# A change to a kernel

A Trainium2 kernel in Tile. Each change is traced through the code before it is run; then its result is given, and at the end why.

## The inputs

From the reference program:

~~~python
D_MODEL = 1024
BATCH = 1
SEQ = 256
DEPTH = 2
EPS = 1e-6
HEAD_DIM = 64
ATTN_PATTERNS = ((128, 1), (512, 4), (2048, 16))
N_ATTN_GROUPS = 3
HEADS_PER_GROUP = 8
N_ATTN_HEADS = N_ATTN_GROUPS * HEADS_PER_GROUP
ATTN_WIDTH = N_ATTN_HEADS * HEAD_DIM
ATTN_OUT_WIDTH = HEADS_PER_GROUP * HEAD_DIM
ROPE_THETA = 10000.0
SSD_WIDTH = 2 * D_MODEL
SSD_HEAD_DIM = 64
SSD_HEADS = SSD_WIDTH // SSD_HEAD_DIM
SSD_GROUPS = 8
SSD_HEADS_PER_GROUP = SSD_HEADS // SSD_GROUPS
SSD_STATE = 128
SSD_CHUNK = 128
SSD_CONV = 4
SSD_XBC_WIDTH = SSD_WIDTH + 2 * SSD_GROUPS * SSD_STATE
LRU_BLOCKS = 16
LRU_BLOCK_WIDTH = 80
LRU_WIDTH = LRU_BLOCKS * LRU_BLOCK_WIDTH
LRU_CONV = 4
LRU_C = 8.0
N_BRANCHES = 3
IN_SPLITS = (ATTN_WIDTH, ATTN_WIDTH, ATTN_WIDTH, SSD_WIDTH, SSD_XBC_WIDTH, SSD_HEADS,
             LRU_WIDTH, LRU_WIDTH, N_BRANCHES * D_MODEL)
IN_COLS = sum(IN_SPLITS)
MOE_GROUPS = 4
EXPERTS_PER_GROUP = 8
N_EXPERTS = MOE_GROUPS * EXPERTS_PER_GROUP
TOP_K = 2
~~~

The reference program's inputs, by name, type and shape:

~~~text
x: float32 [1, 256, 1024]
c: float32 [1, 1024]
positions: int32 [1, 256]
ada_w: float32 [2, 1024, 6144]
ada_b: float32 [2, 6144]
norm1_g: float32 [2, 1024]
norm2_g: float32 [2, 1024]
w_in: float32 [2, 1024, 16416]
ssd_conv_w: float32 [2, 4, 4096]
ssd_conv_b: float32 [2, 4096]
ssd_dt_bias: float32 [2, 32]
ssd_a_log: float32 [2, 32]
ssd_d: float32 [2, 32]
ssd_norm_g: float32 [2, 2048]
lru_conv_w: float32 [2, 4, 1280]
lru_conv_b: float32 [2, 1280]
lru_w_r: float32 [2, 16, 80, 80]
lru_b_r: float32 [2, 1280]
lru_w_i: float32 [2, 16, 80, 80]
lru_b_i: float32 [2, 1280]
lru_lambda: float32 [2, 1280]
w_br_attn: float32 [2, 512, 1024]
w_br_ssd: float32 [2, 2048, 1024]
w_br_lru: float32 [2, 1280, 1024]
w_out: float32 [2, 1024, 1024]
router_wg: float32 [2, 1024, 4]
router_bg: float32 [2, 4]
router_we: float32 [2, 1024, 4, 8]
router_be: float32 [2, 4, 8]
exp_w_gate: float32 [2, 32, 1024, 512]
exp_w_up: float32 [2, 32, 1024, 512]
exp_w_down: float32 [2, 32, 512, 1024]
final_g: float32 [1024]
~~~

## The kernel

This version passes the check below. Parts that the changes do not touch are left out, as marked.

~~~python
import math
from collections import deque
from contextlib import ExitStack
import numpy as np
import concourse.bass as bass
import concourse.tile as tile
from concourse import mybir
F32 = mybir.dt.float32
F32R = mybir.dt.float32r
I32 = mybir.dt.int32
AF = mybir.ActivationFunctionType
OP = mybir.AluOpType
AX = mybir.AxisListType
DEPTH = 2
EPS = 1e-6
NEG = -1e30
CAP = 64
SSD_EVERY = 3
N_PAGES, N_HALF = 41, 10
DENSE, BRANCH, OUT, MOE, MOE_END = (4, 8), (99, 9), (99, 6), (99, 4), (99, 18)
Q0, K0, V0, Z0, X0, DT0, LG0, LX0, MG0 = 0, 1536, 3072, 4608, 6656, 10752, 10784, 12064, 13344
def _chunks():
    ch = []
    def put(kind, i, c0, n=512):
        ch.append((kind, i, [(c0, c0 + n)]))
    b0, c0 = X0 + 2048, X0 + 3072
    for s in range(2):
        put("B", s, b0 + 512 * s)
        put("C", s, c0 + 512 * s)
        put("X", 2 * s, X0 + 1024 * s)
        put("X", 2 * s + 1, X0 + 1024 * s + 512)
    for g in range(3):
        put("v", g, V0 + 512 * g)
    for hp in range(4):
        for kind, base in (("q", Q0), ("k", K0)):
            ch.append((kind, hp, [(base + (8 * g + 2 * hp + j) * 64 + 32 * e, base + (8 * g + 2 * hp + j) * 64 + 32 * e + 32)
                                  for e in range(2) for g in range(3) for j in range(2)]))
    for i in range(4):
        put("z", i, Z0 + 512 * i)
    for n in range(2):
        put("m", (n, 1), MG0 + 1024 + 512 * n)
    put("lx", 0, LX0)
    put("lx", 1, LX0 + 512)
    ch.append(("lxg", 0, [(LX0 + 1024, LX0 + 1280), (LG0, LG0 + 256)]))
    put("lg", 0, LG0 + 256)
    put("lg", 1, LG0 + 768)
    for b in (0, 2):
        for n in range(2):
            put("m", (n, b), MG0 + 1024 * b + 512 * n)
    return ch
CHUNKS = _chunks()
CHUNK_W = [sum(hi - lo for lo, hi in pieces) for _, _, pieces in CHUNKS]
CHUNK_AT = [1024 * sum(CHUNK_W[:i]) for i in range(len(CHUNKS) + 1)]
def _straddles(i):
    return 0 < i < 10 and (128 * i) % 80 != 0
LRU_B = [0]
for _i in range(10):
    LRU_B.append(LRU_B[-1] + (4 if _straddles(_i) else 2))
_COLS = {}
# ... lines 60 to 65 left out
NCOL = _nc
_CONST = {}
# ... lines 68 to 70 left out
    def put(name, a):
        off = sum(p.shape[1] for p in parts)
        _CONST[name] = (off, off + a.shape[1])
        parts.append(np.ascontiguousarray(a, dtype=np.float32))
    le = (i[:, None] <= i[None, :]).astype(np.float32)
# ... lines 76 to 97 left out
CONSTS = _consts()
def bc(ap, shape):
    return ap.to_broadcast(shape)
class Pages:
    def __init__(self, pool, n):
        self.pool, self.n, self.live, self.on_free = pool, n, 0, None
        self.peak = 0
    def get(self, shape, dtype, name):
        assert self.live < self.n, name
        self.live += 1
        self.peak = max(self.peak, self.live)
        return self.pool.tile(shape, dtype, name=name, tag="page")
    def free(self, n=1):
        self.live -= n
        if self.on_free:
            self.on_free()
class Ring:
    def __init__(self, nc, pages, loads):
        self.nc, self.pages, self.loads = nc, pages, deque(loads)
        self.ready = deque()
        self.reserve = 0
        self.ahead = 8
        pages.on_free = self.pump
        self.on = False
    def start(self):
        self.on = True
        self.pump()
    def pump(self):
        while self.on and self.loads and len(self.ready) < self.ahead and self.pages.live < self.pages.n - self.reserve:
            self.issue()
    def issue(self):
        shape, src = self.loads.popleft()
        t = self.pages.get(shape, F32, "w")
        self.nc.sync.dma_start(t, src)
        self.ready.append(t)
    def take(self):
        if not self.ready:
            self.issue()
        t = self.ready.popleft()
        self.pump()
        return t
class Side:
    def __init__(self):
        self.clock, self.threads = 0, []
    def add(self, gen):
        self.threads.append([self.clock, gen])
    def tick(self, most=3):
        self.clock += 1
        n = 0
        for t in list(self.threads):
            if n >= most:
                break
            if t[0] <= self.clock:
                n += 1
                try:
                    t[0] = self.clock + next(t[1])
                except StopIteration:
                    self.threads.remove(t)
    def drain(self, keep=0):
        while len(self.threads) > keep:
            self.tick(99)
def trunk(tc, a, out, dbg=None):
    nc = tc.nc
    ctx = ExitStack()
    with ctx:
        cpool = ctx.enter_context(tc.tile_pool(name="const", bufs=1))
        small = ctx.enter_context(tc.tile_pool(name="small", bufs=1))
        ppool = ctx.enter_context(tc.tile_pool(name="pages", bufs=N_PAGES))
        psum = ctx.enter_context(tc.tile_pool(name="ps", bufs=1, space=bass.MemoryType.PSUM))
        Trunk(tc, nc, a, out, cpool, small, ppool, psum, dbg).run()
class Trunk:
    def __init__(self, tc, nc, a, out, cpool, small, ppool, psum, dbg):
        self.tc, self.nc, self.a, self.out = tc, nc, a, out
        self.cpool, self.small, self.psum = cpool, small, psum
        self.dbg = dbg
        self.pages = Pages(ppool, N_PAGES)
        self.side = Side()
        self.nmain = 0
        self.nsplit = 0
    def dump(self, name, ap):
        if self.dbg and name in self.dbg:
            self.nc.gpsimd.dma_start(self.dbg[name], ap)
    def const(self, name):
        lo, hi = _CONST[name]
        return self.cn[:, lo:hi]
    def col(self, l, name):
        lo, hi = _COLS[name]
        return self.cols[l][:, lo:hi]
    def k(self, shape, name, bufs=2, dtype=F32):
        return self.small.tile(shape, dtype, name=name, tag=name, bufs=bufs)
    def half(self, shape, name, dtype=F32):
        return self.small.tile(shape, dtype, name=name, tag="half", bufs=N_HALF)
    def warm(self, f, after):
        t = self.k([128, 1], "warm", 1)
        self.act(t, after, f, scale=0.0)
    def pm(self):
        t = self.psum.tile([128, 512], F32, name="pm", tag="pm", bufs=4)
        return t
    def ps(self):
        t = self.psum.tile([128, 512], F32, name="pside", tag="pside", bufs=4)
        return t
    def mm(self, o, l, r, start=True, stop=True):
        self.nc.tensor.matmul(o, l, r, start=start, stop=stop, skip_group_check=True)
    def mm3(self, o, lh, ll, rh, rl, start, stop):
        self.mm(o, lh, rh, start, False)
        self.mm(o, lh, rl, False, False)
        self.mm(o, ll, rh, False, stop)
    def tr(self, o, i):
        self.nc.tensor.transpose(o, i, self.ident)
    def act(self, o, i, f, **kw):
        self.nc.scalar.activation(out=o, in_=i, func=f, **kw)
    def copy(self, o, i):
        self.nc.scalar.activation(out=o, in_=i, func=AF.Copy)
    def tt(self, o, x, y, op):
        self.nc.vector.tensor_tensor(out=o, in0=x, in1=y, op=op)
    def ts(self, o, x, s1, op0, s2=None, op1=None):
        if op1 is None:
            self.nc.vector.tensor_scalar(o, x, s1, None, op0=op0)
        else:
            self.nc.vector.tensor_scalar(o, x, s1, s2, op0=op0, op1=op1)
    def stt(self, o, x, s, y, op0, op1):
        self.nc.vector.scalar_tensor_tensor(out=o, in0=x, scalar=s, in1=y, op0=op0, op1=op1)
    def rmax(self, o, x):
        self.nc.vector.tensor_reduce(out=o, in_=x, axis=AX.X, op=OP.max)
    def rsum(self, o, x):
        self.nc.vector.tensor_reduce(out=o, in_=x, axis=AX.X, op=OP.add)
    def split_act(self, hi, lo, src, n=None):
        self.copy(hi, src)
        self.tt(lo, src, hi.bitcast(F32), OP.subtract)
    def run(self):
        nc, a = self.nc, self.a
        self.cn = self.cpool.tile([128, CONSTS.shape[1]], F32, name="cn")
        self.cols = [self.cpool.tile([128, NCOL], F32, name=f"cols{l}") for l in range(DEPTH)]
        self.rows = [self.cpool.tile([128, 100], F32, name=f"rows{l}") for l in range(DEPTH)]
        self.x = [self.pages.get([128, 1024], F32, f"x{b}") for b in range(2)]
        cT = self.cpool.tile([128, 8], F32, name="cT")
        pos = self.cpool.tile([128, 2], I32, name="pos")
# ... lines 235 to 238 left out
        nc.scalar.dma_start(self.cn, a["consts"])
        nc.gpsimd.dma_start(pos, a["positions"])
        nc.gpsimd.dma_start(self.rows[0], a["rows"][0])
        nc.gpsimd.dma_start(self.cols[1], a["cols"][1])
        nc.gpsimd.dma_start(self.rows[1], a["rows"][1])
        self.ident = self.const("ident")
        self.eps = self.cpool.tile([128, 1], F32, name="eps")
        nc.vector.memset(self.eps, EPS)
        self.ler = self.cpool.tile([128, 128], F32R, name="ler")
        self.gtr = self.cpool.tile([128, 128], F32R, name="gtr")
        self.acol = [self.cpool.tile([128, 32], F32, name=f"acol{l}") for l in range(DEPTH)]
        ca = self.k([128, 8], "ca", 1)
        self.act(ca, cT, AF.Silu)
        self.c32 = self.cpool.tile([128, 8, 32], F32, name="c32")
        nc.vector.tensor_copy(self.c32, bc(ca[:, :, None], [128, 8, 32]))
        jobs = self.jobs = [self.layer_jobs(l) for l in range(DEPTH)]
        loads = []
        for l in range(DEPTH):
            for phase in jobs[l]:
                for j in phase:
                    loads += j.loads
            loads += self.expert_loads(l)
        self.ring = Ring(nc, self.pages, loads)
        self.norm_claim(True)
        self.ring.reserve, self.ring.ahead = 6, 99
        self.ring.start()
        self.pos_in = pos
        for l in range(DEPTH):
            self.layer(l, jobs[l])
        self.final()
    def rope_tables(self, pos):
        nc = self.nc
        pf = self.k([128, 2], "pf", 1)
        nc.vector.tensor_copy(pf, pos)
        self.cos = self.cpool.tile([128, 2, 32], F32, name="cos")
        self.sin = self.cpool.tile([128, 2, 32], F32, name="sin")
        self.nsin = self.cpool.tile([128, 2, 32], F32, name="nsin")
        ang = self.k([128, 2, 32], "ang", 1)
        kk = self.k([128, 2, 32], "angk", 1)
        for b in range(2):
            self.ts(ang[:, b], self.const("freq"), pf[:, b:b + 1], OP.mult)
        big = 12582912.0
        self.ts(kk, ang, 1.0 / (2 * math.pi), OP.mult, big, OP.add)
        self.ts(kk, kk, big, OP.subtract)
        c1 = 6.28125
        c2 = 0.0019350051879882812
        c3 = 2 * math.pi - c1 - c2
        for c in (c1, c2, c3):
            self.stt(ang, kk, -c, ang, OP.mult, OP.add)
        self.ts(ang, ang, math.pi - 1e-6, OP.min, -(math.pi - 1e-6), OP.max)
        self.act(self.sin, ang, AF.Sin)
        self.stt(kk, ang, -1.0, ang, OP.mult, OP.max)
        self.ts(kk, kk, -1.0, OP.mult, math.pi / 2, OP.add)
        self.act(self.cos, kk, AF.Sin)
        self.ts(self.nsin, self.sin, -1.0, OP.mult)
    def ada_job(self, l, n, kind, i):
        return Job(self, "ada", [([128, 2, 512], self.a["ada_w"][l, n, q]) for q in range(4)], (l, n, kind, i))
    def ada_finish(self, job):
# ... lines 297 to 311 left out
        for t in range(4):
            self.mm(p[:, t:t + 1], co[:, t * 128:(t + 1) * 128], sel)
        o = self.acol[l][:, i:i + 4]
        bias = {0: "bsc1", 8: "bsh1", 16: "bsc2", 24: "bsh2"}[i - i % 8]
        b = self.col(l, bias)[:, i % 8:i % 8 + 4]
        self.tt(o, p[:, 0:4], b, OP.add)
        if i < 8 or 16 <= i < 24:
            g = self.col(l, "n1" if i < 8 else "n2")[:, i % 8:i % 8 + 4]
            self.stt(o, o, 1.0, g, OP.add, OP.mult)
    def rstd(self, o, ss, n):
        self.act(o, ss, AF.Sqrt, scale=1.0 / n, bias=self.eps)
        self.nc.vector.reciprocal(o, o)
    def norm(self, b, junk):
        ss = self.k([128, 2], "ss", 4)
        for n in range(2):
            sl = slice(512 * n, 512 * n + 512)
            self.act(junk[:, sl], self.x[b][:, sl], AF.Square, accum_out=ss[:, n:n + 1])
            if n == 0:
                self.ts(ss[:, 0:1], ss[:, 0:1], 1.0 / 1024, OP.mult, EPS, OP.add)
        r = self.k([128, 1], "rs", 4)
        self.act(r, ss[:, 1:2], AF.Sqrt, scale=1.0 / 1024, bias=ss[:, 0:1])
        self.nc.vector.reciprocal(r, r)
        return r
    def norm_claim(self, split):
        self.xn = [self.pages.get([128, 1024], F32, "xn") for b in range(2)]
        self.hT = [self.pages.get([128, 4, 256], F32, "hT") for h in range(2)]
        if split:
            self.hh = [self.pages.get([128, 4, 256], F32R, "hh") for h in range(2)]
            self.hl = [self.pages.get([128, 4, 256], F32R, "hl") for h in range(2)]
    def normed(self):
        for b in range(2):
            r = self.norm(b, self.xn[b])
            self.ts(self.xn[b], self.x[b], r, OP.mult)
        return r
    def norm_T(self, l, which, split, then=None):
        gs = self.acol[l][:, 16 * which:16 * which + 8]
        sh = self.acol[l][:, 16 * which + 8:16 * which + 16]
        for kp in range(4):
            p = self.ps().rearrange("p (k t) -> p k t", k=2)
            for k in range(2):
                kc = 2 * kp + k
                for b in range(2):
                    self.tr(p[:, k, b * 128:(b + 1) * 128], self.xn[b][:, kc * 128:(kc + 1) * 128])
            for k in range(2):
                kc = 2 * kp + k
                o = self.hT[kc // 4][:, kc % 4]
                if k:
                    self.act(o, p[:, k], AF.Identity, scale=gs[:, kc:kc + 1], bias=sh[:, kc:kc + 1])
                else:
                    self.ts(o, p[:, k], gs[:, kc:kc + 1], OP.mult, sh[:, kc:kc + 1], OP.add)
            if split:
                h, s = kp // 2, slice(2 * (kp % 2), 2 * (kp % 2) + 2)
                self.split_act(self.hh[h][:, s], self.hl[h][:, s], self.hT[h][:, s])
            if then:
                then(kp)
    def layer_jobs(self, l):
        a = self.a
        pre = []
        if l == 0:
            for i, n in ((0, 2), (4, 3), (8, 0), (12, 1)):
                pre.append(self.ada_job(0, n, "c", i))
        main = []
        extra = [self.ada_job(l, n, "c", i) for i, n in ((16, 8), (20, 9), (24, 6), (28, 7))]
        if l == 0:
            extra += [self.ada_job(1, n, "c", i) for i, n in ((0, 2), (4, 3), (8, 0), (12, 1))]
        gates = [self.ada_job(l, n, "g", i) for i, n in ((0, 4), (1, 5), (2, 10), (3, 11))]
        for ci, (kind, i, _) in enumerate(CHUNKS):
            w = CHUNK_W[ci]
            at = a["w_in"][l:l + 1, CHUNK_AT[ci]:CHUNK_AT[ci + 1]].rearrange("o (q p k n) -> (o q) p k n", q=4, p=128, k=2)
            main.append(Job(self, "tok" if kind in "qkvm" else "feat", [([128, 2, w], at[q]) for q in range(4)], (l, kind, i), w))
            if ci == 0:
                main.append(Job(self, "dt", [([128, 8, 32], a["w_dt"][l])], (l,)))
            if kind == "m":
                n, b = i
                lo, hi = {1: (0, 8), 0: (8, 10), 2: (10, 15)}[b]
                main.append(Job(self, "branch", [([128, 2, 512], a["w_br"][l, n, q]) for q in range(lo, hi)], (l, n, b)))
            if kind == "lg" and i == 1:
                main.append(Job(self, "lru", [([128, LRU_B[2 * q + 2] - LRU_B[2 * q], 128],
                                               a["lru_w"][l][:, LRU_B[2 * q]:LRU_B[2 * q + 2]]) for q in range(5)], (l,)))
            if ci >= 1 and extra:
                main.append(extra.pop(0))
            if kind in ("lx", "lxg", "lg") and gates:
                main.append(gates.pop(0))
        assert not extra and not gates
        loads = []
        for h in range(2):
            for n in range(2):
                loads += [([128, 2, 512], a["w_out"][l, n, 2 * h + q]) for q in range(2)]
        main.append(Job(self, "out", loads, (l,)))
        return [pre, main]
    def layer(self, l, phases):
        self.l = l
        if l == 0:
            self.gate = {}
            self.begin(phases[0])
            self.normed()
            self.rope_tables(self.pos_in)
            self.nc.vector.tensor_copy(self.ler, self.const("le"))
            self.nc.vector.tensor_copy(self.gtr, self.const("gt"))
            self.go_on()
            self.begin(phases[1])
        else:
            self.normed()
        self.layer_start(l)
        self.wr = self.k([128, 8, 36], "wr", 1)
        self.nc.gpsimd.dma_start(self.wr, self.a["w_router"][l])
        self.ring.ahead, self.ring.reserve = DENSE
        self.norm_T(l, 0, True)
        self.dump(f"hT{l}", self.hT[0])
        self.pages.free(4)
        self.go_on()
        self.dump(f"x1_{l}", self.x[0])
        self.moe(l)
        self.dump(f"x2_{l}", self.x[0])
    LEAD = 4
    def begin(self, jobs):
        self.seq = [(j, q) for j in jobs for q in range(len(j.loads))]
        self.split_to = 0
        self.prepare_to(self.LEAD)
    def prepare_to(self, n):
        while self.split_to < min(n, len(self.seq)):
            j, q = self.seq[self.split_to]
            j.prepare(q)
            self.split_to += 1
    def go_on(self):
        pend = None
        for i, (j, q) in enumerate(self.seq):
            if q == 0 and j.kind == "tok" and j.arg[1] == "m" and j.arg[2][1] != 1:
                self.ring.ahead, self.ring.reserve = BRANCH
            if j.kind == "out":
                self.ring.ahead, self.ring.reserve = OUT
                if q == 0:
                    self.norm_claim(False)
            self.prepare_to(i + self.LEAD + 1)
            j.product(q)
            if pend is not None:
                pend.finish()
                pend = None
            if q == len(j.loads) - 1:
                pend = j
            self.side.tick()
        if pend is not None:
            pend.finish()
        self.side.drain()
    def softplus(self, o, x, n):
        u = self.k([128, n], "sp_u", 1)
        s = self.k([128, n], "sp_s", 1)
        q = self.k([128, n], "sp_q", 1)
        p = self.k([128, n], "sp_p", 1)
        self.stt(u, x, -1.0, x, OP.mult, OP.max)
        self.act(u, u, AF.Exp, scale=-1.0)
        self.ts(s, u, 2.0, OP.add)
        self.nc.vector.reciprocal(s, s)
        self.tt(s, s, u, OP.mult)
        self.tt(q, s, s, OP.mult)
        self.ts(p, q, 1.0 / 17, OP.mult)
        for c in (15, 13, 11, 9, 7, 5, 3):
            self.stt(p, p, 1.0 / c, q, OP.add, OP.mult)
# ... lines 470 to 472 left out
    def layer_start(self, l):
        self.xbc, self.yT, self.merged, self.rot = {}, {}, {}, {}
        self.lx, self.lg, self.vt = {}, {}, {}
        self.attn_left = 4
        self.ssd_left = 8
        self.dt = None
    def dt_start(self, l, bank):
        t = self.half([128, 256], "dtT")
        self.copy(t, bank[:, 0:256])
        self.side.add(self.dt_part(l, t))
    def dt_part(self, l, dT):
# ... lines 484 to 488 left out
        rows = self.rows[l]
# ... lines 490 to 500 left out
        av = self.av = self.k([128, 2, 32], "av", 2)
# ... lines 502 to 507 left out
        p = self.ps()
        self.mm(p[:, 0:32], self.const("gt"), av[:, 0])
        self.dec = self.k([128, 32], "dec", 2)
        self.act(self.dec, p[:, 0:32], AF.Exp)
        self.dump(f"dt{l}", dt)
        self.dt = dt
    def chunk_done(self, job):
        l, kind, i = job.arg
        B = job.banks
        if kind in ("B", "C", "X"):
# ... lines 518 to 522 left out
            self.act(page, page, AF.Silu)
            self.xbc[kind, i] = page
            if kind == "X" and i % 2:
                s = i // 2
                self.side.add(self.ssd_groups(l, range(4 * s, 4 * s + 4)))
        elif kind in ("q", "k"):
            self.rot[kind, i] = [self.rope(B[b], b) for b in range(2)]
            if kind == "k":
                self.side.add(self.attn_pair(l, i))
        elif kind == "v":
            v = self.pages.get([128, 2, 512], F32, "v")
            for b in range(2):
                self.copy(v[:, b], B[b])
            self.vt[i] = v
        elif kind in ("lx", "lxg", "lg"):
            for t in range(4):
                src = B[t // 2][:, (t % 2) * 256:(t % 2) * 256 + 256]
                if kind == "lx" or (kind == "lxg" and t < 2):
                    ti = 4 * i + t if kind == "lx" else 8 + t
                    if ti % 4 == 0:
                        self.lx[ti // 4] = self.third(ti // 4, "lx")
                    self.conv(self.lx[ti // 4][:, ti % 4], src, self.col(l, "lcw")[:, ti * 4:ti * 4 + 4],
                              self.col(l, "lcb")[:, ti:ti + 1])
                else:
                    ti = t - 2 if kind == "lxg" else 2 + 4 * i + t
                    if ti % 4 == 0:
                        self.lg[ti // 4] = self.third(ti // 4, "lg")
                    self.copy(self.lg[ti // 4][:, ti % 4], src)
        elif kind == "z":
            z = self.pages.get([128, 4, 256], F32, "z")
            for t in range(2):
                self.copy(z[:, 2 * t:2 * t + 2], B[t])
            if i == 0:
                self.zT = ([], [])
# ... lines 557 to 563 left out
    def conv(self, o, src, w, b):
        self.act(o, src, AF.Identity, scale=w[:, 3:4], bias=b)
        for s in (1, 2, 3):
            self.stt(o[:, s:], src[:, :256 - s], w[:, 3 - s:4 - s], o[:, s:], OP.mult, OP.add)
    def rope(self, src, b):
        o = self.half([128, 6, 2, 32], "rot")
        t = self.half([128, 6, 2, 32], "rott")
        s4 = src[:, 0:384].rearrange("p (e h f) -> p e h f", e=2, h=6)
        self.tt(o.rearrange("p h e f -> p e h f"), s4, bc(self.cos[:, b][:, None, None, :], [128, 2, 6, 32]), OP.mult)
        self.tt(t[:, :, 0], s4[:, 1], bc(self.nsin[:, b][:, None, :], [128, 6, 32]), OP.mult)
        self.tt(t[:, :, 1], s4[:, 0], bc(self.sin[:, b][:, None, :], [128, 6, 32]), OP.mult)
        self.tt(o, o, t, OP.add)
        return o
    def attn_pair(self, l, hp):
        T = {}
# ... lines 579 to 600 left out
        for gs in ((0, 1), (2,)):
# ... lines 602 to 613 left out
        P = [[Pa[:, j], Pb[j]] for j in range(2)]
# ... lines 615 to 624 left out
        py = self.ps()
# ... lines 626 to 643 left out
        hi, lo = self.rot[0]
# ... lines 645 to 649 left out
    def ssd_groups(self, l, groups):
        yield 1
        while self.dt is None:
            yield 1
        for g in groups:
            self.ssd_group(l, g)
            yield SSD_EVERY
        self.pages.free(2)
    def ssd_group(self, l, g):
        Bt = self.xbc["B", g // 4][:, g % 4]
        Ct = self.xbc["C", g // 4][:, g % 4]
        X = self.xbc["X", g // 2]
        xo = 2 * (g % 2)
        hs = slice(4 * g, 4 * g + 4)
        le = bc(self.const("le")[:, None, :], [128, 4, 128])
        L = self.pages.get([128, 2, 4, 128], F32, "L")
        for c in range(2):
            R = self.pages.get([128, 2, 4, 128], F32R, "R")
# ... lines 668 to 683 left out
        D = self.pages.get([128, 1024], F32, "D")
        xd = D[:, 0:512].rearrange("p (c h d) -> p c h d", c=2, h=4)
        x0 = D[:, 512:768].rearrange("p (h d) -> p h d", h=4)
        E = D[:, 768:1024].rearrange("p (j t) -> p j t", j=2)
# ... lines 688 to 721 left out
        hi = self.pages.get([128, 4, 256], F32R, "yzh")
        lo = self.pages.get([128, 4, 256], F32R, "yzl")
# ... lines 724 to 742 left out
    def third(self, u, name, dtype=F32):
        return self.pages.get([128, 4, 256], dtype, name) if u < 2 else self.half([128, 2, 256], name, dtype)
# ... lines 745 to 748 left out
        def x(i):
            return self.lx[i // 4][:, i % 4]
        def done(i):
            p = self.lp.pop(i)
            r, ig = self.lr[i // 4][:, i % 4], self.li[i // 4][:, i % 4]
            self.act(r, p[:, 0], AF.Sigmoid, bias=self.col(l, "lbr")[:, i:i + 1])
            self.act(ig, p[:, 1], AF.Sigmoid, bias=self.col(l, "lbi")[:, i:i + 1])
            self.act(self.lt[i // 4][:, i % 4], r, AF.Tanh, scale=self.k8[:, 0, i:i + 1])
            self.tt(ig, ig, x(i), OP.mult)
# ... lines 758 to 805 left out
    def wait(self, b):
        while b not in self.yT:
            self.side.tick(99)
        return self.yT[b]
    def branch_done(self, job):
        l, n, b = job.arg
        B = job.banks
# ... lines 813 to 824 left out
        if b == 2:
# ... lines 826 to 828 left out
            for u in range(2):
                p = self.ps()
                for t in range(2):
                    for bb in range(2):
                        kc = 2 * u + t
                        self.tr(p[:, t * 256 + bb * 128:t * 256 + bb * 128 + 128], mg[:, bb, kc * 128:(kc + 1) * 128])
                p3 = p.rearrange("p (t f) -> p t f", t=2)
                self.split_act(hi[:, 2 * u:2 * u + 2], lo[:, 2 * u:2 * u + 2], p3)
            self.pages.free()
            self.yT[3 + n] = ([hi], [lo])
            if n == 1:
                self.warm(AF.Sqrt, mg[:, 1, 0:1])
                self.pages.free(4)
    def out_done(self, job):
        g = self.gate[job.arg[0], 0]
        for n in range(2):
            for b in range(2):
                t = self.half([128, 512], "ot")
                sl = slice(512 * n, 512 * n + 512)
                self.tt(t, job.banks[2 * n + b], g[:, sl], OP.mult)
                self.tt(self.x[b][:, sl], self.x[b][:, sl], t, OP.add)
        self.pages.free(5)
    def expert_loads(self, l):
        a, out = self.a, []
        for i in range(16):
            for w, nq in (("exp_g", 4), ("exp_u", 4), ("exp_d", 4)):
                for q in range(nq):
                    for e in (2 * i, 2 * i + 1):
                        out.append(([128, 2, 512], a[w][l, e, q]))
        return out
    def logits(self, bank, kp):
        for kc in (2 * kp, 2 * kp + 1):
            for b in range(2):
                self.mm(bank[:, b * 36:b * 36 + 36], self.hT[kc // 4][:, kc % 4, b * 128:(b + 1) * 128], self.wr[:, kc],
                        kc + b == 0, kc == 7)
    def route(self, l, bank):
        nc = self.nc
        lg = bank[:, 0:72].rearrange("p (b e) -> p b e", b=2)
        bias = self.rows[l][:, 64:100][:, None, :]
        gl = self.k([128, 2, 4], "rgl", 1)
        le = self.k([128, 2, 4, 8], "rle", 1)
        self.tt(gl, lg[:, :, 0:4], bc(bias[:, :, 0:4], [128, 2, 4]), OP.add)
        self.tt(le.rearrange("p b g e -> p b (g e)"), lg[:, :, 4:36], bc(bias[:, :, 4:36], [128, 2, 32]), OP.add)
        self.dump(f"lg{l}", le)
        le = le.rearrange("p b g e -> p (b g) e")
        m = self.k([128, 2, 1], "rm", 1)
        oh = self.k([128, 2, 4], "roh", 1)
        eg = self.k([128, 2, 4], "reg", 1)
        pg = self.k([128, 2, 1], "rpg", 1)
        m1 = self.k([128, 8, 1], "rm1", 1)
        m2 = self.k([128, 8, 1], "rm2", 1)
        o1 = self.k([128, 8, 8], "ro1", 1)
        o2 = self.k([128, 8, 8], "ro2", 1)
        lx = self.k([128, 8, 8], "rlx", 1)
        def first_max(o, x, mx, wts, r, n):
            t = self.k([128, r, 1], f"rfm{r}", 2)
            self.rmax(mx, x)
            yield
            self.tt(o, x, bc(mx, [128, r, n]), OP.is_equal)
            yield
            self.tt(o, o, bc(wts[:, None, :], [128, r, n]), OP.mult)
            yield
            self.rmax(t, o)
            yield
            self.tt(o, o, bc(t, [128, r, n]), OP.is_equal)
            yield
        def experts():
            yield from first_max(o1, le, m1, self.const("w8"), 8, 8)
            self.stt(lx, o1, -3e38, le, OP.mult, OP.add)
            yield
            yield from first_max(o2, lx, m2, self.const("w8"), 8, 8)
        def groups():
            yield from first_max(oh, gl, m, self.const("w4"), 2, 4)
            self.tt(eg, gl, bc(m, [128, 2, 4]), OP.subtract)
            yield
            self.act(eg, eg, AF.Exp)
            yield
            self.rsum(pg, eg)
            yield
# ... lines 908 to 913 left out
        A = self.k([128, 2, 4, 8], "rA", 1)
# ... lines 915 to 929 left out
        self.ts(w1, e4, 1.0, OP.add)
        self.tt(w1, w1, bc(pg, [128, 2, 4]), OP.mult)
        nc.vector.reciprocal(w1, w1)
        self.tt(w1, w1, oh, OP.mult)
        self.tt(w2, w1, e4, OP.mult)
        W = self.W = self.k([128, 2, 32], "rW", 1)
        r8 = lambda ap: bc(ap.rearrange("p b g -> p (b g)")[:, :, None], [128, 8, 8])
        self.tt(o1, o1, r8(w1), OP.mult)
        self.tt(o2, o2, r8(w2), OP.mult)
# ... lines 939 to 943 left out
        mf = self.k([128, 1], "rmf", 1)
        def rest():
            self.stt(self.wo, self.pos, float(CAP) + 0.5, W, OP.is_gt, OP.mult)
            self.rmax(mf, p2[:, 64:96])
            nc.vector.tensor_copy(self.most, mf)
        return rest
    def moe(self, l):
        nc, ring, pages = self.nc, self.ring, self.pages
        xn = self.xn
        self.warm(AF.Exp, self.normed())
        bank = self.pm()
        self.norm_T(l, 1, False, lambda kp: self.logits(bank, kp))
        rest = self.route(l, bank)
        pages.free(2)
        acol = self.acol[l]
        gs, sh = acol[:, 16:24], acol[:, 24:32]
        g2 = self.gate[l, 1]
        st = {}
        def gather(i):
            SS = self.half([128, 2, 2, 128], "S")
            S, Sw = SS[:, 0], SS[:, 1]
            at = [(b, e, slice(64 * e, 64 * e + 64), self.pos[:, b, 2 * i + e:2 * i + e + 1]) for b in range(2) for e in range(2)]
            for b, e, sl, pe in at:
                self.ts(S[:, b, sl], self.const("slot"), pe, OP.is_equal)
            for b, e, sl, pe in at:
                self.ts(Sw[:, b, sl], self.const("slot"), pe, OP.is_equal, self.W[:, b, 2 * i + e:2 * i + e + 1], OP.mult)
            xe = pages.get([128, 8, 128], F32, "xe")
            for h in range(2):
                p = self.ps().rearrange("p (k s) -> p k s", k=4)
                for k in range(4):
                    kc = 4 * h + k
                    for b in range(2):
                        self.mm(p[:, k], xn[b][:, kc * 128:(kc + 1) * 128], S[:, b], b == 0, b == 1)
                for k in range(4):
                    kc = 4 * h + k
                    if k % 2:
                        self.act(xe[:, kc], p[:, k], AF.Identity, scale=gs[:, kc:kc + 1], bias=sh[:, kc:kc + 1])
                    else:
                        self.ts(xe[:, kc], p[:, k], gs[:, kc:kc + 1], OP.mult, sh[:, kc:kc + 1], OP.add)
            p = self.ps()
            for b in range(2):
                self.tr(p[:, b * 128:(b + 1) * 128], Sw[:, b])
            SwT = self.half([128, 2, 128], "SwT")
            nc.vector.tensor_copy(SwT.rearrange("p b t -> p (b t)"), p[:, 0:256])
            st[i] = (xe, SwT)
        def up_part(i):
            xe, SwT = st[i]
            pb = []
            for w in range(2):
                p = self.pm()
                for q in range(4):
                    wa, wb = ring.take(), ring.take()
                    for k in range(2):
                        kc = 2 * q + k
                        for e, wt in ((0, wa), (1, wb)):
                            self.mm(p[64 * e:64 * e + 64], xe[:, kc, 64 * e:64 * e + 64], wt[:, k], kc == 0, kc == 7)
                    pages.free(2)
                pb.append(p)
            pages.free()
            av = self.half([128, 512], "ea")
            self.act(av, pb[0], AF.Silu)
            self.tt(av, av, pb[1], OP.mult)
            return av
        def down_part(i, av):
            p = self.ps()
            for k in range(4):
                self.tr(p[:, k * 128:(k + 1) * 128], av[:, k * 128:(k + 1) * 128])
            aT = self.half([128, 4, 128], "eaT")
            self.copy(aT.rearrange("p k s -> p (k s)"), p)
            ye = pages.get([128, 1024], F32, "ye")
            for n in range(2):
                p = self.pm()
                for q in range(2):
                    wa, wb = ring.take(), ring.take()
                    for k in range(2):
                        kc = 2 * q + k
                        for e, wt in ((0, wa), (1, wb)):
                            self.mm(p[64 * e:64 * e + 64], aT[:, kc, 64 * e:64 * e + 64], wt[:, k], kc == 0, kc == 3)
                    pages.free(2)
                sl = slice(512 * n, 512 * n + 512)
                self.tt(ye[:, sl], p, g2[:, sl], OP.mult)
            return ye
        def combine(i, ye):
            SwT = st[i][1]
            for n in range(2):
                for b in range(2):
                    p = self.ps()
                    sl = slice(512 * n, 512 * n + 512)
                    self.mm(p, SwT[:, b], ye[:, sl])
                    self.tt(self.x[b][:, sl], self.x[b][:, sl], p, OP.add)
            pages.free()
        gather(0)
        ring.ahead, ring.reserve = MOE
        ring.pump()
        rest()
        ye = None
        for i in range(16):
            if i == 13:
                ring.ahead, ring.reserve = MOE_END
            av = up_part(i)
            if i == 15:
                self.warm(AF.Sqrt, av[:, 0:1])
            if ye is not None:
                combine(i - 1, ye)
            if i + 1 < 16:
                gather(i + 1)
            if i == 14 and l + 1 < DEPTH:
                keep = self.xn, self.hT
                self.norm_claim(True)
                nxt = self.xn, self.hT
                self.xn, self.hT = keep
            ye = down_part(i, av)
        if l + 1 < DEPTH:
            self.begin(self.jobs[l + 1][1])
        combine(15, ye)
        self.overflow(l, xn)
        pages.free(3)
        if l + 1 < DEPTH:
            self.xn, self.hT = nxt
    def overflow(self, l, xn):
        nc, tc, a = self.nc, self.tc, self.a
        flag = nc.values_load(self.most[0:1, 0:1], min_val=0, max_val=256)
        with tc.If(flag > CAP):
            hT = self.hT = [self.pages.get([128, 4, 256], F32, "hT") for h in range(2)]
            self.norm_T(l, 1, False)
            with tc.For_i(0, 32, 1) as e:
                pw = {}
                for w in ("exp_g", "exp_u"):
                    pw[w] = [self.pm(), self.pm()]
                    for q in range(4):
                        t = self.pages.pool.tile([128, 2, 512], F32, name="ow", tag="page")
                        nc.sync.dma_start(t, a[w][l, bass.ds(e, 1), q].rearrange("o p k n -> (o p) k n"))
                        for k in range(2):
                            kc = 2 * q + k
                            for b in range(2):
                                self.mm(pw[w][b], hT[kc // 4][:, kc % 4, b * 128:(b + 1) * 128], t[:, k], kc == 0, kc == 7)
                aT = []
                for b in range(2):
                    av = self.half([128, 512], "oa")
                    self.act(av, pw["exp_g"][b], AF.Silu)
                    self.tt(av, av, pw["exp_u"][b], OP.mult)
                    p = self.ps()
                    for k in range(4):
                        self.tr(p[:, k * 128:(k + 1) * 128], av[:, k * 128:(k + 1) * 128])
                    t = self.half([128, 4, 128], "oaT")
                    self.copy(t.rearrange("p k s -> p (k s)"), p)
                    aT.append(t)
                for n in range(2):
                    pd = [self.pm(), self.pm()]
                    for q in range(2):
                        t = self.pages.pool.tile([128, 2, 512], F32, name="ow", tag="page")
                        nc.sync.dma_start(t, a["exp_d"][l, bass.ds(e, 1), 2 * n + q].rearrange("o p k n -> (o p) k n"))
                        for k in range(2):
                            kc = 2 * q + k
                            for b in range(2):
                                self.mm(pd[b], aT[b][:, kc], t[:, k], kc == 0, kc == 3)
                    sl = slice(512 * n, 512 * n + 512)
                    for b in range(2):
                        t = self.half([128, 512], "oy")
                        self.tt(t, pd[b], self.gate[l, 1][:, sl], OP.mult)
                        self.stt(self.x[b][:, sl], t, self.wo[:, b, bass.ds(e, 1)], self.x[b][:, sl], OP.mult, OP.add)
            self.pages.free(2)
    def final(self):
        nc = self.nc
        fg = self.pages.get([128, 1024], F32, "fg")
        src = self.a["final_g"]
        nc.gpsimd.dma_start(fg, bass.AP(tensor=src.tensor, offset=src.offset, ap=[[0, 128], [1, 1024]]))
        for b in range(2):
            o = self.pages.get([128, 1024], F32, "o")
            r = self.norm(b, o)
            self.stt(o, self.x[b], r, fg, OP.mult, OP.mult)
            nc.sync.dma_start(self.out[b * 128:(b + 1) * 128], o)
class Job:
    def __init__(self, T, kind, loads, arg, width=512):
        self.T, self.kind, self.loads, self.arg, self.width = T, kind, loads, arg, width
        self.hl = {}
    def prepare(self, q):
        T = self.T
# ... lines 1122 to 1126 left out
        hi = T.pages.get(shape, F32R, "wh")
        lo = T.pages.get(shape, F32R, "wl")
# ... lines 1129 to 1140 left out
        self.hl[q] = (hi, lo)
# ... lines 1142 to 1166 left out
        hi, lo = self.hl.pop(q)
# ... lines 1168 to 1204 left out
    def finish(self):
        T = self.T
        if self.kind in ("lru", "dt"):
            return
        {"ada": T.ada_finish, "tok": T.chunk_done, "feat": T.chunk_done, "branch": T.branch_done,
         "out": T.out_done}[self.kind](self)
def _tiles(w, rows, n):
    lead = w.shape[:-2]
    k = len(lead)
    w = w.reshape(lead + (rows // 256, 2, 128, n, 512))
    return np.ascontiguousarray(w.transpose(tuple(range(k)) + (k + 3, k, k + 2, k + 1, k + 4)))
def lay_out(inp):
    L = DEPTH
    f = {k: np.asarray(v) for k, v in inp.items()}
    def cols(v):
        return v.reshape(L, -1, 128).transpose(0, 2, 1)
# ... lines 1221 to 1240 left out
        at, before = slice(128 * i, 128 * i + 128), slice(128 * i - 128, 128 * i)
# ... lines 1242 to 1268 left out
def kernel(**inputs):
# ... lines 1270 to 1273 left out
    for name, arr in lay_out(inputs).items():
        arrays[f"in_{name}_dram"] = arr
        args[name] = nc.dram_tensor(f"in_{name}_dram", arr.shape, mybir.dt.from_np(arr.dtype), kind="ExternalInput").ap()
    out = nc.dram_tensor("out_0_dram", (256, 1024), F32, kind="ExternalOutput").ap()
# ... lines 1278 to 1282 left out
~~~

## The check

Each version is built for the chip and then run in the instruction-level simulator with its race detector on. The run must end, and the outputs must be finite and agree with the reference within bounds. A version can fail by a data race, a semaphore race, a deadlock, NaN or inf, wrong values, a read of memory that it has not written, or a refusal by the build. The simulator fills memory that was never written with NaN and refuses most reads of bytes that still belong to an earlier tile. Tile gives a tile its slot at its first write; tiles of one tag take their slots in the order in which the code first writes them, while other ready work may be reordered; a deadlock over slots is found when the kernel is built. The race detector takes semaphore waits and drains, with what follows from them, as order. Queue order serves between TensorE's matmuls and transposes, except in the row-tile case below; on another engine it does not order a compute instruction's write after an earlier compute instruction's read, whatever the distance. It also counts as data races, when nothing orders them, two engines on one PSUM bank and 32-partition quadrant, reads included; two matmuls from different row tiles of one tiling mode into one bank and quadrant; and two Pool instructions in which different Q7 cores both read or both write the same 16 partitions, the cores being counted from each operand's start partition. A wait on an engine's compute instruction covers its earlier compute instructions. Most reads of SBUF or PSUM bytes last written under another tensor's name are refused, padding included.

## Change 1, to the kernel above

~~~diff
--- before.py
+++ after.py
@@ -259,7 +259,7 @@
                     loads += j.loads
             loads += self.expert_loads(l)
         self.ring = Ring(nc, self.pages, loads)
-        self.norm_claim(True)
+        self.dense_claim()
         self.ring.reserve, self.ring.ahead = 6, 99
         self.ring.start()
         self.pos_in = pos
@@ -332,38 +332,67 @@
         self.act(r, ss[:, 1:2], AF.Sqrt, scale=1.0 / 1024, bias=ss[:, 0:1])
         self.nc.vector.reciprocal(r, r)
         return r
-    def norm_claim(self, split):
-        self.xn = [self.pages.get([128, 1024], F32, "xn") for b in range(2)]
-        self.hT = [self.pages.get([128, 4, 256], F32, "hT") for h in range(2)]
-        if split:
-            self.hh = [self.pages.get([128, 4, 256], F32R, "hh") for h in range(2)]
-            self.hl = [self.pages.get([128, 4, 256], F32R, "hl") for h in range(2)]
-    def normed(self):
+    def dense_claim(self):
+        self.hT, self.hh, self.hl = [[self.pages.get([128, 4, 256], d, n) for h in range(2)]
+                                     for n, d in (("hT", F32), ("hh", F32R), ("hl", F32R))]
+    def dense_norm(self, l):
+        self.dg = []
         for b in range(2):
-            r = self.norm(b, self.xn[b])
-            self.ts(self.xn[b], self.x[b], r, OP.mult)
-        return r
-    def norm_T(self, l, which, split, then=None):
-        gs = self.acol[l][:, 16 * which:16 * which + 8]
-        sh = self.acol[l][:, 16 * which + 8:16 * which + 16]
+            d = self.half([128, 128], "dg")
+            self.ts(d, self.ident, self.norm(b, self.hh[b].bitcast(F32).rearrange("p k t -> p (k t)")), OP.mult)
+            self.dg.append(d)
+    def dense_T(self, l):
         for kp in range(4):
             p = self.ps().rearrange("p (k t) -> p k t", k=2)
             for k in range(2):
                 kc = 2 * kp + k
                 for b in range(2):
-                    self.tr(p[:, k, b * 128:(b + 1) * 128], self.xn[b][:, kc * 128:(kc + 1) * 128])
+                    self.mm(p[:, k, b * 128:(b + 1) * 128], self.x[b][:, kc * 128:(kc + 1) * 128], self.dg[b])
+            h, s = kp // 2, slice(2 * (kp % 2), 2 * (kp % 2) + 2)
+            self.modulate(l, 0, kp, p)
+            self.split_act(self.hh[h][:, s], self.hl[h][:, s], self.hT[h][:, s])
+        self.pages.free(2)
+    def modulate(self, l, which, kp, p):
+        gs = self.acol[l][:, 16 * which:16 * which + 8]
+        sh = self.acol[l][:, 16 * which + 8:16 * which + 16]
+        for k in range(2):
+            kc = 2 * kp + k
+            o = self.hT[kc // 4][:, kc % 4]
+            if k:
+                self.act(o, p[:, k], AF.Identity, scale=gs[:, kc:kc + 1], bias=sh[:, kc:kc + 1])
+            else:
+                self.ts(o, p[:, k], gs[:, kc:kc + 1], OP.mult, sh[:, kc:kc + 1], OP.add)
+    def x_T(self, kp, xn):
+        p = self.ps().rearrange("p (k t) -> p k t", k=2)
+        for k in range(2):
+            kc = 2 * kp + k
+            for b in range(2):
+                self.tr(p[:, k, b * 128:(b + 1) * 128], xn[b][:, kc * 128:(kc + 1) * 128])
+        return p
+    def router_start(self, l):
+        gs, sh = self.acol[l][:, 16:24], self.acol[l][:, 24:32]
+        wr = self.k([128, 8, 36], "wr", 1)
+        self.nc.gpsimd.dma_start(wr, self.a["w_router"][l])
+        yield 1
+        p = self.ps()
+        for kc in range(8):
+            self.mm(p[:, 0:36], bc(sh[:, kc:kc + 1], [128, 128]), wr[:, kc], kc == 0, kc == 7)
+        self.rbias = self.k([128, 36], "rbias", 1)
+        self.tt(self.rbias, p[:, 0:36], self.rows[l][:, 64:100], OP.add)
+        self.tt(wr, wr, bc(gs[:, :, None], [128, 8, 36]), OP.mult)
+        self.wr = wr
+    def logits(self, n):
+        if n == 0:
+            self.lbank = self.pm()
+        for kp in (2 * n, 2 * n + 1):
+            p = self.x_T(kp, self.x)
+            o = self.hT[kp // 2][:, 2 * (kp % 2):2 * (kp % 2) + 2]
+            self.copy(o[:, 0], p[:, 0])
+            self.nc.vector.tensor_copy(o[:, 1], p[:, 1])
             for k in range(2):
                 kc = 2 * kp + k
-                o = self.hT[kc // 4][:, kc % 4]
-                if k:
-                    self.act(o, p[:, k], AF.Identity, scale=gs[:, kc:kc + 1], bias=sh[:, kc:kc + 1])
-                else:
-                    self.ts(o, p[:, k], gs[:, kc:kc + 1], OP.mult, sh[:, kc:kc + 1], OP.add)
-            if split:
-                h, s = kp // 2, slice(2 * (kp % 2), 2 * (kp % 2) + 2)
-                self.split_act(self.hh[h][:, s], self.hl[h][:, s], self.hT[h][:, s])
-            if then:
-                then(kp)
+                for b in range(2):
+                    self.mm(self.lbank[:, b * 36:b * 36 + 36], o[:, k, b * 128:(b + 1) * 128], self.wr[:, kc], kc + b == 0, kc == 7)
     def layer_jobs(self, l):
         a = self.a
         pre = []
@@ -404,21 +433,18 @@
         if l == 0:
             self.gate = {}
             self.begin(phases[0])
-            self.normed()
+            self.dense_norm(l)
             self.rope_tables(self.pos_in)
             self.nc.vector.tensor_copy(self.ler, self.const("le"))
             self.nc.vector.tensor_copy(self.gtr, self.const("gt"))
             self.go_on()
-            self.begin(phases[1])
         else:
-            self.normed()
+            self.dense_norm(l)
+        self.begin(phases[1])
         self.layer_start(l)
-        self.wr = self.k([128, 8, 36], "wr", 1)
-        self.nc.gpsimd.dma_start(self.wr, self.a["w_router"][l])
         self.ring.ahead, self.ring.reserve = DENSE
-        self.norm_T(l, 0, True)
+        self.dense_T(l)
         self.dump(f"hT{l}", self.hT[0])
-        self.pages.free(4)
         self.go_on()
         self.dump(f"x1_{l}", self.x[0])
         self.moe(l)
@@ -441,7 +467,8 @@
             if j.kind == "out":
                 self.ring.ahead, self.ring.reserve = OUT
                 if q == 0:
-                    self.norm_claim(False)
+                    self.xn, self.hT = [[self.pages.get([128, 1024], F32, n).rearrange(r, t=256) for b in range(2)]
+                                        for n, r in (("xn", "p (k t) -> p (k t)"), ("hT", "p (k t) -> p k t"))]
             self.prepare_to(i + self.LEAD + 1)
             j.product(q)
             if pend is not None:
@@ -529,6 +556,8 @@
             self.rot[kind, i] = [self.rope(B[b], b) for b in range(2)]
             if kind == "k":
                 self.side.add(self.attn_pair(l, i))
+                if i == 3:
+                    self.side.add(self.router_start(l))
         elif kind == "v":
             v = self.pages.get([128, 2, 512], F32, "v")
             for b in range(2):
@@ -847,6 +876,7 @@
                 sl = slice(512 * n, 512 * n + 512)
                 self.tt(t, job.banks[2 * n + b], g[:, sl], OP.mult)
                 self.tt(self.x[b][:, sl], self.x[b][:, sl], t, OP.add)
+            self.logits(n)
         self.pages.free(5)
     def expert_loads(self, l):
         a, out = self.a, []
@@ -856,19 +886,13 @@
                     for e in (2 * i, 2 * i + 1):
                         out.append(([128, 2, 512], a[w][l, e, q]))
         return out
-    def logits(self, bank, kp):
-        for kc in (2 * kp, 2 * kp + 1):
-            for b in range(2):
-                self.mm(bank[:, b * 36:b * 36 + 36], self.hT[kc // 4][:, kc % 4, b * 128:(b + 1) * 128], self.wr[:, kc],
-                        kc + b == 0, kc == 7)
-    def route(self, l, bank):
+    def route(self, l, r):
         nc = self.nc
-        lg = bank[:, 0:72].rearrange("p (b e) -> p b e", b=2)
-        bias = self.rows[l][:, 64:100][:, None, :]
         gl = self.k([128, 2, 4], "rgl", 1)
         le = self.k([128, 2, 4, 8], "rle", 1)
-        self.tt(gl, lg[:, :, 0:4], bc(bias[:, :, 0:4], [128, 2, 4]), OP.add)
-        self.tt(le.rearrange("p b g e -> p b (g e)"), lg[:, :, 4:36], bc(bias[:, :, 4:36], [128, 2, 32]), OP.add)
+        for o, lo, hi in ((gl, 0, 4), (le.rearrange("p b g e -> p b (g e)"), 4, 36)):
+            for b in range(2):
+                self.stt(o[:, b], self.lbank[:, 36 * b + lo:36 * b + hi], r[b], self.rbias[:, lo:hi], OP.mult, OP.add)
         self.dump(f"lg{l}", le)
         le = le.rearrange("p b g e -> p (b g) e")
         m = self.k([128, 2, 1], "rm", 1)
@@ -950,10 +974,13 @@
     def moe(self, l):
         nc, ring, pages = self.nc, self.ring, self.pages
         xn = self.xn
-        self.warm(AF.Exp, self.normed())
-        bank = self.pm()
-        self.norm_T(l, 1, False, lambda kp: self.logits(bank, kp))
-        rest = self.route(l, bank)
+        r = []
+        for b in range(2):
+            r.append(self.norm(b, xn[b]))
+        self.warm(AF.Exp, r[1])
+        for b in range(2):
+            self.ts(xn[b], self.x[b], r[b], OP.mult)
+        rest = self.route(l, r)
         pages.free(2)
         acol = self.acol[l]
         gs, sh = acol[:, 16:24], acol[:, 24:32]
@@ -1004,12 +1031,14 @@
             self.act(av, pb[0], AF.Silu)
             self.tt(av, av, pb[1], OP.mult)
             return av
-        def down_part(i, av):
+        def turn(av):
             p = self.ps()
             for k in range(4):
                 self.tr(p[:, k * 128:(k + 1) * 128], av[:, k * 128:(k + 1) * 128])
             aT = self.half([128, 4, 128], "eaT")
             self.copy(aT.rearrange("p k s -> p (k s)"), p)
+            return aT
+        def down_part(i, aT):
             ye = pages.get([128, 1024], F32, "ye")
             for n in range(2):
                 p = self.pm()
@@ -1038,34 +1067,34 @@
         rest()
         ye = None
         for i in range(16):
+            if i == 8:
+                ring.reserve = 10
+            if i == 10:
+                self.overflow(l, xn)
+                ring.ahead, ring.reserve = MOE
             if i == 13:
                 ring.ahead, ring.reserve = MOE_END
             av = up_part(i)
             if i == 15:
                 self.warm(AF.Sqrt, av[:, 0:1])
+            aT = turn(av)
             if ye is not None:
                 combine(i - 1, ye)
             if i + 1 < 16:
                 gather(i + 1)
             if i == 14 and l + 1 < DEPTH:
-                keep = self.xn, self.hT
-                self.norm_claim(True)
-                nxt = self.xn, self.hT
-                self.xn, self.hT = keep
-            ye = down_part(i, av)
-        if l + 1 < DEPTH:
-            self.begin(self.jobs[l + 1][1])
+                self.dense_claim()
+            ye = down_part(i, aT)
         combine(15, ye)
-        self.overflow(l, xn)
         pages.free(3)
-        if l + 1 < DEPTH:
-            self.xn, self.hT = nxt
     def overflow(self, l, xn):
         nc, tc, a = self.nc, self.tc, self.a
+        print("OV", self.pages.live, len(self.ring.ready), self.ring.reserve)
         flag = nc.values_load(self.most[0:1, 0:1], min_val=0, max_val=256)
         with tc.If(flag > CAP):
             hT = self.hT = [self.pages.get([128, 4, 256], F32, "hT") for h in range(2)]
-            self.norm_T(l, 1, False)
+            for kp in range(4):
+                self.modulate(l, 1, kp, self.x_T(kp, xn))
             with tc.For_i(0, 32, 1) as e:
                 pw = {}
                 for w in ("exp_g", "exp_u"):
~~~

### Trace

1. The hunks in order.
- run: `self.dense_claim()` takes six pages (hT, hh, hl), not eight.
- `dense_norm` and `dense_T`: two `dg` tiles of tag "half"; the transposes become matmuls against diag(r).
- `modulate`, `x_T`: split out of `norm_T`.
- `router_start`: a side thread that loads wr, forms rbias and scales wr in place.
- `logits(n)`: unnormalised x is transposed, and the products go to `self.lbank`, tag pm.
- layer: `begin(phases[1])` comes after `dense_norm` in both layers; dense frees fall from 4 to 2.
- go_on: xn and hT pages are claimed inline with rearranges.
- chunk_done starts `router_start`; out_done calls `self.logits(n)`.
- route: `stt` with r[b] and rbias.
- moe: the norm comes first, `turn` is moved up, `overflow` moves to i == 10, and reserve is 10 from i == 8.
- overflow: a print, and `modulate` over `x_T`.

2. Shapes in `dense_norm`. `self.hh[b].bitcast(F32).rearrange("p k t -> p (k t)")` is [128,1024], and `norm` slices it 0:512 and 512:1024 as Square's scratch. The scratch is never read as data. Each quarter is rewritten by `self.copy(hi, src)` under the same tile before any product reads it. `dg = ident * r` has a [128,1] fp32 scalar, which is legal on VectorE.

3. Does `dense_T` give the same transpose? `self.mm(p[:, k, b*128:...], self.x[b][:, kc*128:...], self.dg[b])` contracts over the token: out[feature, t] = x[t, feature] * r[t]. Four groups share one 2 KiB bank, each with start=True and one product. The Trainium skill's PSUM page says that `first_mm` clears bits, not data; nothing accumulates afterwards, so the earlier quarters stay. `modulate` then applies gs and sh for kc = 0..7. For l = 0, acol columns 0:16 come from phase 0, whose `go_on` precedes `dense_T`; for l = 1 they come from the extra jobs of layer 0.

4. ACT and DVE read one p bank in `modulate`, and again in `logits` (`self.copy(o[:, 0], p[:, 0])` beside `tensor_copy(o[:, 1], p[:, 1])`). Would that be a bank conflict? These tiles lie outside any critical section, and the framework serializes two engines on one bank of one tensor, so an order exists.

5. The router algebra. The old logits are (x r gs + sh) @ wr + bias, which equals r * (x @ (gs wr)) + (sh @ wr + bias). `router_start` multiplies sh by the unscaled wr first and then runs `self.tt(wr, wr, bc(gs...), OP.mult)`. The write after the matmul's reads is a tracked dependency on one tile. `bc(sh[:, kc:kc + 1], [128, 128])` is a stationary operand whose column step is 0; dim 0 still steps one row, as an operand must. The output is 128 equal rows of 36, which fits one bank.

6. Are acol columns 16:32 written before `router_start`? Extra jobs are popped from ci = 1; layer 0 has eight (ci 1..8), layer 1 four (ci 1..4). The "k" chunk with i = 3 is ci = 8 + 3 + 7 = 18, so they are finished by then. After `yield 1` the thread resumes on a later tick, and many jobs (z, m, lx, lg, branch) come before out, so `self.wr` and `self.rbias` are set before `logits(0)`. In layer 1 the single wr buffer waits for layer 0's last logits matmul, which is earlier code.

7. Slots of tag pm. `product` is left out, but out_done reads `job.banks[2 * n + b]`, four banks. If all four are pm tiles, is lbank a fifth among 4 bufs? At n = 0 both `tt` reads of banks 0 and 1 precede `self.logits(n)`, so their last uses precede lbank's first write. In that case lbank can take one of those slots while banks 2 and 3 live on. No cycle forms.

8. lbank accumulation. Only kc + b == 0 starts. At kc = 0, b = 1, columns 36:72 have clear bits, so that matmul overwrites; later ones add. At n = 1, kc = 4..7 continue in the same bank, and `x_T` transposes go to other banks. For n = 0, kp is 0 and 1, columns 0:512 of x, exactly the half just updated; for n = 1, columns 512:1024. hT[kp // 2] is hT[n], rows 0:2 and then 2:4.

9. go_on's claim: "p (k t) -> p (k t)" leaves xn [128,1024], and the other pattern gives hT [128,4,256]. Four pages, as before.

10. route. `self.stt(o[:, b], self.lbank[:, 36*b+lo:36*b+hi], r[b], self.rbias[:, lo:hi], ...)`: one PSUM tensor, one SBUF tensor, one pointer scalar; widths 4 and 32. r[0] and r[1] sit in "rs", four buffers, and are not displaced. `bias` and `lg` vanish from route; printed lines no longer name them, though lines 908 to 913, 915 to 929 and 939 to 943 are left out.

11. Pages at the start. The ring fills to 41 - 6 = 35 whichever claim is used. In `begin(phases[1])`, if each prepare takes two pages and frees one (`prepare` is partly left out), live runs 35, 37, 36, 38, 37, 39, 38, 40, 39; the assertion needs live < 41 before a get, and holds. `dense_T` frees two, giving 37. The first go_on trips with DENSE lower it from 37. This is two above the old start, within 41.

12. Overflow at i == 10: does it run out of slots, or does `free(2)` inside `tc.If` pump a load that only a taken branch would issue? From i = 8 the limit is 41 - 10 = 31. Sixteen takes in up_part bring live down from about 38. In i = 9, `gather` and ye add pages, then four `free(2)` calls return live to 31 with a pump. At i = 10 two hT gets make 33, and `free(2)` gives 31; the test `live < 31` is false, so nothing is issued inside the branch. Eight physical slots remain for the "ow" tiles. Four pm banks serve `pw`, all earlier pm tiles having had their last read. In "half", SwT of 9 and 10 stay, leaving eight slots for oa, oaT and oy.

13. Values there. `self.most` and `self.wo` are written by `rest()` before the loop. xn still holds x * r, written before the x updates of `combine`, and overflow adds into x, which commutes with later combines up to rounding. `self.hT` is replaced, but `dense_claim` sets it again at i == 14. The print only reports.

14. Tail. `turn(av)` before `combine` adds one early half tile: SwT twice, ea, eaT, SS and the new SwT make six of ten. At i = 14 six pages are claimed under a limit of 23. After `combine(15)`, `free(3)` and the pump, `dense_norm(1)` reads x after those adds. `begin` then takes about four net pages, far below 41.

15. Weighing. No step found a fault. The riskiest new access is lbank, a fifth pm tile if all four banks of out are pm tiles, closed in that case by the n = 0 `tt` reads standing before `self.logits(n)`; next is the overflow move, closed by `ring.reserve = 10` two trips earlier. What remains is whether the builder accepts the step-0 stationary operand. The forecast is that the version passes.

Verdict before the run: it passes the check (chance of passing: 82 in 100).

### Result

The version deadlocked.

~~~text
DeadlockException: Deadlock detected!
Tile hT_8115 (needed by I-8114, BassTileConditionalBlock from kernel.py::1094) is waiting for a slot of tag 'page' of pool 'pages' (bufs=41); only 31 of that tag's slots are held (by gate_5034, w_7939, w_7941, w_7947, w_7949, w_7955, w_7957, w_7963, w_7965, w_7972, w_7974, w_7980, w_7982, w_7988, w_7990, w_7996, w_7998, w_8000, w_8024, w_8077, w_8079, w_8087, w_8089, w_8095, w_8097, x0_72, x1_73, xe_8035, xn_6085, xn_6086, ye_8067), but this control-flow block can't start until as many are free as its body uses.
If the tiles on a line above must be live at the same time, raise bufs= for their tag or give some of them another tag.
  line 1307, in kernel: with tile.TileContext(nc) as tc:
~~~

## Trying a fix

The message says that the `tc.If` block of `overflow` cannot start: it needs as many free "page" slots as its body uses, and 31 of 41 are held, leaving 10. The held names are 24 `w` pages plus x0, x1, two xn, gate, xe and ye, so 31 live pages, exactly the limit 41 - 10 set at `i == 8`. The body first writes two hT and, per iteration, 4 + 4 + 4 = 12 "ow" tiles, up to 14 slots. Step 12 took eight slots after hT as enough. The line that set it off is `ring.reserve = 10`, together with moving `overflow` into the expert loop, where the ring is full. A repair must leave at least 14 slots outside the held pages; the reserve supplies that and keeps the move to `i == 10`.

~~~diff
--- before.py
+++ after.py
@@ -1069,5 +1069,5 @@
         for i in range(16):
             if i == 8:
-                ring.reserve = 10
+                ring.reserve = 16
             if i == 10:
                 self.overflow(l, xn)
~~~

The limit becomes 25. Each trip consumes 24 `w` pages, so live settles at 25 before `i == 10`, leaving 16 slots for at most 14. Inside the branch hT makes 27 and `free(2)` returns to 25, so no load is issued there. The main risk is tag "half": two SwT stay held and the body writes eight tiles, exactly ten. The pm and pside tiles written earlier have all had their last use. A fault elsewhere may still be hidden. Chance of passing: 81 in 100.

The patched version was refused by the build.

~~~text
DOES NOT COMPILE: [INTERNAL_ERROR] [NCC_INLA001] Unhandled exception with message: === BIR verification failed ===
Reason: Instruction output is consumed by FP32r matmult I-351 but is not rounded to FP32r
Instruction: I-157
Opcode: Activation
Instruction Source: (Activation: I-157)Source Kernel "kernel:"File "kernel.py",line 208
Output index: 0
Argument AP:
Access Pattern: [[1024,128],[1,512]]
Offset: 0
Memory Location: {hh_97}@SB<0,175328>(128x4096)#Internal DebugInfo: <hh_97||[128, 4, 256]>
[cut]
~~~

### A second try, on top of the first

The slot deadlock is gone; the build now refuses a second fault that it had hidden. I-157 is an Activation writing hh_97 at offset 0, [1,512], in a 128x4096-byte page, and the FP32r matmul I-351 consumes it. Those are the shape and place of the Square in `norm`, whose scratch in `dense_norm` is `self.hh[b].bitcast(F32)`. The bitcast stores plain fp32 in a tile whose other writes are rounded, and the refusal shows that the later `self.copy(hi, src)` does not excuse it. Step 2 argued only from values. The change set it off by moving the scratch from `xn`. A repair can use an F32 scratch already claimed: `self.hT[b]` is F32, has 1024 columns, and `modulate` rewrites it before `split_act` reads it. The scratch in `moe` is F32 `xn`, so needs nothing.

~~~diff
--- before.py
+++ after.py
@@ -340,5 +340,5 @@
         for b in range(2):
             d = self.half([128, 128], "dg")
-            self.ts(d, self.ident, self.norm(b, self.hh[b].bitcast(F32).rearrange("p k t -> p (k t)")), OP.mult)
+            self.ts(d, self.ident, self.norm(b, self.hT[b].rearrange("p k t -> p (k t)")), OP.mult)
             self.dg.append(d)
     def dense_T(self, l):
~~~

No unrounded write then reaches hh, and hT feeds no product in the dense phase, only `split_act`. The page count stays the same; hT now takes its slots in `dense_norm` instead of hh, both claimed already. `modulate` overwrites all eight [128,256] blocks, and that write waits for Square as one on the same tile. The remaining risk is that this refusal hid another one, chiefly the stationary operand of step 0 in `router_start`, or a simulator fault not reached so far. Chance of passing: 83 in 100.

The patched version passed the check.

The last run passes: with reserve 16 the block is placed, and with the scratch in `self.hT[b]` the build accepts the kernel; the first edit alone was refused, the second was not run without the first, and the patched version was not run on a chip. That hT feeds no product in the dense phase rests partly on lines of `Job` that are left out. Both cure their faults. Up to six pages of read-ahead are given up from `i == 8` to `i == 10`. "A repair must leave at least 14 slots" is unproven: ten failed and 16 passed.

## Why change 1 failed

The rule is in the first message: the block "can't start until as many are free as its body uses". The `"ow"` tiles come from `self.pages.pool.tile`, so the `Pages` count never sees them, and the held `w` pages are read by `up_part(10)` and later calls, which are traced after the block. The original call stood after `combine(15, ye)`, under the reserve of 18 that `MOE_END` sets.

The second rule is the build's, as its message puts it for an Activation's output: what an FP32r matmul consumes has to be written rounded to FP32r. It names a writer of the tile whose values are overwritten before any product reads them, so the verdict does not follow values through time. The original kept the scratch in `self.xn[b]`, an F32 page that feeds transposes and plain F32 products.

On a chip. The build stops while the instructions are being ordered, so no program exists and nothing reaches a chip.

The trace in hindsight. Step 12 went wrong: "Eight physical slots remain for the "ow" tiles." The count was right, but the tiles were never set against it. The step seems to assume that they would rotate through eight slots inside the block, as tiles do in straight code. The loops print twelve of them, and a `tc.If` block is scheduled as one discrete unit, so its slots have to be free before it starts. Comparing reserve 10 with the 18 of `MOE_END`, under which the old call ran, would also have raised the doubt.

Step 13 followed the values of the moved call and step 14 the tail, without returning to its slots. Step 15 then cited `ring.reserve = 10` as the line that closes the move, the very line that leaves too few.

Step 2 missed the second fault. "The scratch is never read as data" is true, but it answers a question of values; the `bitcast(F32)` on a tile that products read as F32R called for a question about what the build accepts. Step 15 looked for a refusal only at the step-0 stationary operand, which the build accepts in the patched version.

To carry over. When a `tc.If` or loop block is moved to a place with fewer free slots, count every tile its body takes of each tag, up to the tag's `bufs` (the original passes with eight `pm` tiles in the body and four buffers), those allocated past the kernel's own page counter included, and compare with the slots not held by earlier tiles whose last readers are in the block or traced after it. When scratch is moved into an F32R tile that matmuls read, check the dtype of every write to it: the build can refuse a plain fp32 write even where a later rounded one replaces its values.
